# Decoder layer with top-k attention, convolution branch and gated feed-forward

A Trainium2 kernel in raw Bass, and a series of changes to it. Each change is traced through the code, then its result is given.

The kernel runs one decoder layer over 1024 prompt rows and 64 sample rows: input projections, a causal convolution branch, attention over selected keys and a paged cache, the output projection, and a gated feed-forward network. The sync engine loads activations, cache pages and weight units; the Pool engine splits each weight unit into `w_hi` and `w_lo`, and the tensor engine forms each product with a weight unit from three matmuls into the eight banks of `ps`. The scalar and vector engines evacuate `ps`, split activations into high and low parts, and do norms, softmax and top-k. The feed-forward part is a runtime loop of `FG` = 11 passes on every engine except Pool, which splits the first pass's units ahead of a loop of 10; each pass handles two 128-wide chunks of the hidden dimension. All ordering between engines is by counting semaphores, most of whose thresholds grow with the unit, tile or pass number.

## The inputs

The reference program's inputs, by name, type and shape:

~~~text
x_prompt: float32 [1, 1024, 1024]
x_sample: float32 [8, 8, 1024]
cache_k: float32 [1, 80, 128, 4, 64]
cache_v: float32 [1, 80, 128, 4, 64]
cache_idx_k: float32 [1, 80, 128, 64]
state_conv: float32 [1, 8, 30, 512]
page_table: int32 [8, 8]
attn_norm_g: float32 [1, 1024]
w_in: float32 [1, 1024, 3152]
q_norm_g: float32 [1, 64]
k_norm_g: float32 [1, 64]
conv_dw_w: float32 [1, 31, 512]
conv_dw_b: float32 [1, 512]
conv_ln_g: float32 [1, 512]
conv_ln_b: float32 [1, 512]
w_out: float32 [1, 1024, 1024]
ffn_norm_g: float32 [1, 1024]
w_gate: float32 [1, 1024, 2816]
w_up: float32 [1, 1024, 2816]
w_down: float32 [1, 2816, 1024]
~~~

## The kernel

This version passes the check below. Parts that the changes do not touch are left out, as marked.

~~~python
from contextlib import ExitStack
import numpy as np
import concourse.bass as bass
from concourse import mybir
F32 = mybir.dt.float32
F32R = mybir.dt.float32r
BF16 = mybir.dt.bfloat16
I32 = mybir.dt.int32
ALU = mybir.AluOpType
ACT = mybir.ActivationFunctionType
AX_X = mybir.AxisListType.X
P = 128
D = 1024
S = 1024
NS, TS = 8, 8
PAST, PAGE = 1024, 128
NPG = PAST // PAGE
C = 512
NH, NKV, HD = 8, 4, 64
NI, ID = 16, 64
TOPK = 256
W = 31
F = 2816
KT = D // P
CT = C // P
SR = NS * TS
ROWS = S + SR
NT = S // P + 1
SAMPLE = NT - 1
SKEYS = PAST + TS
FIRST = TOPK // P
NSEL = S // P - FIRST
U_VAL, U_GATE, Q_AT, KV_AT = 0, C, 2 * C, 2 * C + NH * HD
QI_AT = KV_AT + 2 * NKV * HD
KI_AT = QI_AT + NI * ID
KIW = ID + NI
FAR = -2.0e38
TAKEN = -3.0e38
DROP = -1.0e30
RMS_EPS, LN_EPS = 1e-6, 1e-5
RAW, SLOTS = 2, 6
N_KIW, N_QI, N_KV, N_Q, N_U, N_OUT, N_FFN = 0, 1, 9, 13, 17, 25, 33
FG = F // P // 2
BLOCKS = [(0, 384), (384, 768), (768, ROWS)]
ALL = [SAMPLE] + list(range(S // P))
SEL = [SAMPLE] + list(range(FIRST, S // P))
CHUNKS = [ALL, SEL, SEL, ALL, ALL, ALL, ALL]
BASE = [sum(len(c) for c in CHUNKS[:i]) for i in range(8)]
def rows_of(t):
    return SR if t == SAMPLE else P
def cols_of(t):
    return slice(t * P, t * P + rows_of(t))
def acc_at(t):
    return sum((j + 1) * P for j in range(FIRST, t))
def dve_parts(n):
    return max(0, n + 1 - 4 * NH)
def mask_at(t):
    return sum((j + 1) * P for j in range(t))
K_ID, K_TRI, K_COS, K_SIN = 0, P, 2 * P, 2 * P + NT * 16
K_M = K_SIN + NT * 16
K_E = K_M + SR
K_NEW = K_E + P
K_GQ = K_NEW + TS
K_GK = K_GQ + HD
K_CW = K_GK + HD
K_CB = K_CW + CT * W
K_LG = K_CB + CT
K_LB = K_LG + CT
K_END = K_LB + CT
# ... lines 70 to 92 left out
def decoder_program(nc, A, O):
    ctx = ExitStack()
    with ctx:
        def sb(name, shape, dt=F32):
            return ctx.enter_context(nc.sbuf_tensor(name, shape, dt))
        def sem(name):
            return ctx.enter_context(nc.semaphore(name))
# ... lines 100 to 122 left out
        def at(name, off, shape, dt=F32):
            return nc.alloc_sbuf_tensor_at(name, shape, dt, offset=arena + off)
# ... lines 125 to 146 left out
        PU = W - 1
        UC = PU + S + NS * (PU + TS)
# ... lines 149 to 177 left out
        q_scr = nc.dram_tensor("q_scratch", [NT, P, NH * HD], F32, kind="Internal").ap()
        ps = ctx.enter_context(nc.psum_tensor("ps", [P, 8, 512], F32))
        def wide(b, n, r=slice(0, P)):
            return ps[r, b:b + -(-n // 512), :].rearrange("p a b -> p (a b)")[:, 0:n]
        consts_in = sem("consts_in")
        consts_made = sem("consts_made")
        x_in = [sem(f"x_in{i}") for i in range(3)]
        g_in = sem("g_in")
# ... lines 186 to 281 left out
        up_mm = sem("up_mm")
        silu_f = sem("silu_f")
        f_ready = sem("f_ready")
        f_hi_ready = sem("f_hi_ready")
        f_lo_ready = sem("f_lo_ready")
        down_mm = sem("down_mm")
        y_added = sem("y_added")
        stores = sem("stores")
        fence_pool = sem("fence_pool")
        fence_dve = sem("fence_dve")
        ident = kf[:, K_ID:K_ID + P]
        nsteps = NSEL * NI
        ck = A["cache_kt"]
        SQ = SR // 2
        block = ctx.enter_context(nc.Block())
        @block.sync
        def _(sp):
            def unit_source(n):
# ... lines 300 to 310 left out
                return A["w_out"][pair * 256:pair * 256 + 256, c * 512:c * 512 + 512].rearrange(
                    "(k p) n -> p k n", p=P)
            def load_unit(n):
                if n >= RAW:
                    sp.wait_ge(split_lo, n - RAW + 1)
                dst = w_raw[:, n % RAW, :]
                if n < N_QI:
                    dst = dst[:, 0:KT * KIW].rearrange("p (k n) -> p k n", k=KT)
                elif N_U <= n < N_OUT:
                    dst = dst.rearrange("p (k n) -> p k n", k=KT)
                else:
                    dst = dst.rearrange("p (k n) -> p k n", k=2)
                sp.dma_start(dst, unit_source(n)).then_inc(raw_in[n % RAW], 16)
            def load_x(o):
                t = ALL[o]
                if o >= 3:
                    sp.wait_ge(xn_ready, o - 2)
                src = A["x_sample"] if t == SAMPLE else A["x_prompt"][cols_of(t), :]
                sp.dma_start(xin[0:rows_of(t), o % 3, :], src).then_inc(x_in[o % 3], 16)
# ... lines 330 to 332 left out
            load_x(2)
            sp.dma_start(kf[:, :], A["kf"]).then_inc(consts_in, 16)
            sp.dma_start(pages[:, :], A["page_table"]).then_inc(consts_in, 16)
            sp.dma_start(kb[:, :], A["kb"]).then_inc(consts_in, 16)
            load_unit(0)
            load_unit(1)
            for o in range(3, NT):
                load_x(o)
            sp.dma_start(O["conv_sample"][:, 0:PU - TS, :], A["state"][:, TS:PU, :]).then_inc(cst_out, 16)
            for n in range(2, 17):
                load_unit(n)
            sp.wait_ge(consts_in, 48)
            sp.wait_ge(qit_ps, NSEL)
            for b in range(NS):
# ... lines 347 to 353 left out
                                 ).then_inc(kis_in[b % 2], 16)
            def load_states(ct):
                if ct == 0:
                    sp.wait_ge(kt_ready, 3)
                    sp.wait_ge(stores, 16 * 6)
                if ct >= 2:
                    sp.wait_ge(conv_done, 2 * (ct - 1))
                dst = u[:, ct % 2, PU + S:].rearrange("p (b w) -> p b w", b=NS)[:, :, 0:PU]
                sp.dma_start(dst, A["state_t"][ct * P:(ct + 1) * P]).then_inc(u_state[ct % 2], 16)
            for n in range(17, 21):
                load_unit(n)
            load_states(0)
            load_states(1)
            for n in range(21, 25):
                load_unit(n)
            load_states(2)
            load_states(3)
            def load_q(i):
                if i == 0:
                    sp.wait_ge(mixc_lo, len(BLOCKS))
                    sp.wait_ge(mixc_hi, len(BLOCKS))
                    for r in range(3):
                        sp.wait_ge(q_out[r], 48)
                if i >= 2:
                    sp.wait_ge(qt_ps, i - 1)
                r = rows_of(i)
                sp.dma_start(q_ld[0:r, i % 2, :], q_scr[i, 0:r, :]).then_inc(q_in[i % 2], 16)
            for n in range(25, 33):
                load_unit(n)
            for i in range(S // P + 1):
                load_q(i)
            sp.wait_ge(mixa_lo, S // P)
            sp.wait_ge(mixa_hi, S // P)
            sp.wait_ge(cst_out, 16 * 3)
            sp.dma_start(v_new[:, :, :], O["v_sample"].rearrange("b t c -> t b c")).then_inc(vn_in, 16)
            for b in range(NS):
                if b >= 2:
                    sp.wait_ge(spv_done, b - 1)
                for j in range(NPG):
                    pg = sp.value_load(pages[0:1, b * NPG + j:b * NPG + j + 1], min_val=0,
                                       max_val=ck.shape[0] - 1)
                    sp.dma_start(kt_b[b % 2][:, :, j * PAGE:(j + 1) * PAGE],
                                 ck[bass.ds(pg, 1)].rearrange("o (a p) s -> p (o a) s", a=2)
                                 ).then_inc(kv_in[b % 2], 16)
                    sp.dma_start(v_b[b % 2][:, j, :],
                                 A["cache_v"][bass.ds(pg, 1)].rearrange("o s c -> s (o c)")
                                 ).then_inc(kv_in[b % 2], 16)
            sp.wait_ge(mixs_lo, 1)
            sp.wait_ge(mixs_hi, 1)
            sp.dma_start(x1[:, 0:SAMPLE, :], A["x_prompt"].rearrange("(t p) d -> p t d", p=P)).then_inc(x1_in, 16)
            sp.dma_start(x1[0:SR, SAMPLE, :], A["x_sample"]).then_inc(x1_in, 16)
            sp.dma_start(gbc1[:, :], A["ffn_norm_g"].broadcast_to([P, D])).then_inc(g_in, 16)
            gv = A["w_gate"].rearrange("(k p) f -> p k f", p=P)
            uv = A["w_up"].rearrange("(k p) f -> p k f", p=P)
            with sp.Fori(0, FG) as g:
                for j in range(6):
                    sp.wait_ge(split_lo, g * 6 + (N_FFN + j - RAW + 1))
                    slot = (N_FFN + j) % RAW
                    c = 2 * g + (j // 2 if j < 4 else j - 4)
                    if j < 4:
                        sp.dma_start(w_raw[:, slot, :].rearrange("p (k n) -> p k n", k=KT),
                                     (gv, uv)[j % 2][:, :, bass.ds(c * P, P)]).then_inc(raw_in[slot], 16)
                    else:
                        sp.dma_start(w_raw[:, slot, :], A["w_down"][bass.ds(c * P, P), :]).then_inc(raw_in[slot], 16)
            for o in range(NT):
                t = ALL[o]
                sp.wait_ge(y_added, 1 + 2 * NT * (FG - 1) + 2 * o + 2)
                dst = O["y_sample"] if t == SAMPLE else O["y_prompt"][cols_of(t), :]
                sp.dma_start(dst, x1[0:rows_of(t), t, :]).then_inc(stores, 16)
            sp.wait_ge(stores, 16 * (6 + NT))
        @block.gpsimd
        def _(pool):
            pool.memset(half_neg[:, :], -0.5).then_inc(pool_step, 1)
            pool.memset(w_all[:, :, :], 0.0).then_inc(consts_made, 1)
            pool.memset(ones[:, :], 1.0 / C).then_inc(consts_made, 1)
            def width(n):
                return KT * KIW if n == 0 else D
            def used(n):
                if n == 0:
                    return proj_done, BASE[1]
                if N_U <= n < N_OUT:
                    return u_mm, 3 * (n - N_U + 1)
                c, i = divmod(n - N_QI, 4) if n < N_U else divmod(n - N_OUT, 4)
                late = 0 if n < N_U else 4
                return (w_used, 3 * (c + late) + i + 1) if i < 3 else (proj_done, BASE[c + late + 2])
            def split(n):
                w = width(n)
                pool.wait_ge(raw_in[n % RAW], 16 * (n // RAW + 1))
                if n >= SLOTS:
                    pool.wait_ge(*used(n - SLOTS))
                pool.tensor_copy(w_hi[:, n % SLOTS, 0:w], w_raw[:, n % RAW, 0:w]).then_inc(split_hi, 1)
                pool.wait_ge(split_hi, n + 1)
                pool.tensor_tensor(w_lo[:, n % SLOTS, 0:w], w_raw[:, n % RAW, 0:w],
                                   w_hi[:, n % SLOTS, 0:w].bitcast(F32), ALU.subtract).then_inc(split_lo, 1)
            def row_rs(q, r, width_):
                pool.wait_ge(ms_ready, q + 1)
                pool.tensor_scalar(rs[0:r, q:q + 1], ms[0:r, q:q + 1], 1.0 / width_, RMS_EPS,
                                   ALU.mult, ALU.add).then_inc(pool_step, 1)
                pool.wait_ge(pool_step, q + 2)
                pool.tensor_tensor(rs[0:r, q:q + 1], rs[0:r, q:q + 1], half_neg[0:r, 0:1],
                                   ALU.pow).then_inc(rs_ready, 1)
            def head_inverse(n, r, heads):
                pool.wait_ge(head_ms, n + 1)
                pool.tensor_tensor(hs[0:r, 2 + n % 2, 0:heads], hs[0:r, n % 2, 0:heads],
                                   half_neg[0:r, 0:heads], ALU.pow).then_inc(head_rs, 1)
            for o in range(NT):
# ... lines 460 to 467 left out
                        split(m)
                head_inverse(n, rows_of(ALL[n % NT]), NKV if n < NT else NH)
            for n in range(21, 25):
                split(n)
            for n in range(25, 31):
                split(n)
            for k in range(len(BLOCKS)):
                a, b = BLOCKS[k]
                pool.wait_ge(lnv_ready, k + 1)
                pool.tensor_tensor(lnr[:, 0:b - a], lnr[:, 0:b - a], half_neg[:, 0:b - a],
                                   ALU.pow).then_inc(lnr_ready, 1)
            for n in range(31, 33):
                split(n)
            for o in range(NT):
                row_rs(NT + o, rows_of(ALL[o]), D)
            for j in range(6):
                split(N_FFN + j)
            with pool.Fori(0, FG - 1) as g:
                for j in range(6):
                    n = N_FFN + 6 + j
                    slot, raw = n % SLOTS, n % RAW
                    pool.wait_ge(raw_in[raw], g * 48 + 16 * (n // RAW + 1))
                    if j < 4:
                        pool.wait_ge((gate_mm, up_mm)[j % 2], g * 6 + 3 * (j // 2 + 1))
                    elif j == 4:
                        pool.wait_ge(w_used, g + (3 * 6 + 1))
                    else:
                        pool.wait_ge(down_mm, g * (2 * NT) + (2 * NT + 1))
                    pool.sem_inc(fence_pool, 1)
                    pool.tensor_copy(w_hi[:, slot, :], w_raw[:, raw, :]).then_inc(split_hi, 1)
                    pool.wait_ge(split_hi, g * 6 + (n + 1))
                    pool.tensor_tensor(w_lo[:, slot, :], w_raw[:, raw, :], w_hi[:, slot, :].bitcast(F32),
                                       ALU.subtract).then_inc(split_lo, 1)
        @block.tensor
        def _(pe):
            def unit(n, k, width_):
                s = slice(k * width_, (k + 1) * width_)
                return w_hi[:, n % SLOTS, s], w_lo[:, n % SLOTS, s]
            def three(out, a_hi, a_lo, b_hi, b_lo, first, last):
                pe.matmul(out, a_hi, b_hi, start=first, stop=False)
                pe.matmul(out, a_hi, b_lo, start=False, stop=False)
                return pe.matmul(out, a_lo, b_hi, start=False, stop=last)
            def transpose_rows(q, src, r):
                pe.wait_ge(xn_ready, q + 1)
                if q % NT >= 4:
                    pe.wait_ge(hi_ready, q - 3)
                    pe.wait_ge(lo_ready, q - 3)
                for k in range(KT):
                    b = 2 * (q % NT % 4) + k // 4
                    mm = pe.transpose(ps[:, b, (k % 4) * P:(k % 4) * P + r], src[:, k * P:(k + 1) * P],
                                      ident[0:r, 0:r])
                mm.then_inc(xt_done, 1)
            def last_in_bank(c, t):
                first = 5 if c >= 5 else 0
                if t == 4:
                    return BASE[c] - BASE[first] + 1
                b = 4 if t == SAMPLE else t
                if c == first or b not in CHUNKS[c - 1]:
                    return None
                return BASE[c - 1] - BASE[first] + CHUNKS[c - 1].index(b) + 1
            def project(c, n0, width_, evac):
# ... lines 529 to 532 left out
                for gi, group in enumerate(groups):
# ... lines 534 to 537 left out
                    for k in range(KT):
# ... lines 539 to 548 left out
                        if gi == 2 and k % per == per - 1 and k < KT - 1:
                            mm.then_inc(w_used, 1)
            pe.wait_ge(consts_in, 48)
            for o in range(NT):
                transpose_rows(o, xn[0:rows_of(ALL[o]), o % 2, :], rows_of(ALL[o]))
# ... lines 554 to 567 left out
            def index_transposes(i):
                pe.wait_ge(qi_ready, 2 * (NSEL + 1))
                if i > 0:
                    pe.wait_ge(qit_ready, 2 * i)
                for j in range(8):
                    mm = pe.transpose(ps[:, 6 + j // 4, (j % 4) * P:(j % 4 + 1) * P],
                                      qi_tok[:, i, j * P:(j + 1) * P], ident)
                mm.then_inc(qit_ps, 1)
# ... lines 576 to 598 left out
            KB = [(0, 512), (512, 1024), (1024, SKEYS)]
            def weigh(b):
                pe.wait_ge(srelu_done, b + 1)
                for j, (a, z) in enumerate(KB):
                    mm = pe.matmul(ps[0:SR, 3 + j, 0:z - a], w_all[:, b, :], rl[:, b % 2, a:z],
                                   start=(b == 0), stop=(b == NS - 1))
                mm.then_inc(sw_mm, 1)
# ... lines 606 to 653 left out
            pe.wait_ge(conv_done, 2 * CT)
            pe.wait_ge(consts_made, 2)
            for k, (a, z) in enumerate(BLOCKS):
                if k > 0:
# ... lines 658 to 669 left out
            NA = NH * (S // P)
            def query_transposes(i):
                pe.wait_ge(q_in[i % 2], 16 * (i // 2 + 1))
                if i > 1:
                    pe.wait_ge(mixa_hi, i - 1)
                    pe.wait_ge(mixa_lo, i - 1)
                r = rows_of(i)
                for j in range(4):
                    mm = pe.transpose(ps[:, 7, j * P:j * P + r], q_ld[0:r, i % 2, j * P:(j + 1) * P], ident[0:r, 0:r])
                mm.then_inc(qt_ps, 1)
            def head(h):
                g = h // 2
                return g % 2, g // 2, (g // 2) * 2 + h % 2
# ... lines 683 to 718 left out
            def output_transposes(i):
                pe.wait_ge(o_ready, i + 1)
                pe.wait_ge(qt_ready, min(i + 2, S // P + 1))
                for j in range(4):
                    mm = pe.transpose(ps[:, 7, j * P:(j + 1) * P], o_tok[:, j * P:(j + 1) * P], ident)
                mm.then_inc(ot_ps, 1)
# ... lines 725 to 765 left out
                pe.wait_ge(vn_in, 16)
                if pr > 0:
                    pe.wait_ge(so_ready, pr)
                for par in range(2):
                    b = 2 * pr + par
                    rows = slice(par * SR, (par + 1) * SR)
                    for s in range(NPG + 1):
                        k = P if s < NPG else TS
                        v = v_b[par][:, s, :] if s < NPG else v_new[:, b, :]
                        mm = pe.matmul(ps[rows, 6, 0:NKV * HD], pt_s[0:k, s, rows], v, start=(s == 0), stop=(s == NPG))
                    mm.then_inc(spv_done, 1)
                pe.wait_ge(so_ready, pr + 1)
                if pr > 0:
                    pe.wait_ge(sot_ready, pr)
                for p in range(2):
                    mm = pe.transpose(ps[:, 7, p * P:(p + 1) * P], o_s[:, p * P:(p + 1) * P], ident)
                mm.then_inc(sot_ps, 1)
            pe.wait_ge(sot_ready, NS // 2)
            pe.wait_ge(mixs_hi, 1)
            pe.wait_ge(mixs_lo, 1)
            project(5, N_OUT, 512, x1_ready)
            project(6, N_OUT + 4, 512, x1_ready)
            pe.wait_ge(x1_ready, 2 * NT)
            for o in range(NT):
                transpose_rows(NT + o, xn1[0:rows_of(ALL[o]), o % 2, :], rows_of(ALL[o]))
            pe.wait_ge(hi_ready, 2 * NT)
            pe.wait_ge(lo_ready, 2 * NT)
            pe.sem_inc(down_mm, 1)
            with pe.Fori(0, FG) as g:
                for c in range(2):
                    for gu in range(2):
                        n = N_FFN + 2 * c + gu
                        pe.wait_ge(split_lo, g * 6 + (n + 1))
                        for j, (a, z) in enumerate(BLOCKS):
                            done = 3 * c + j
                            pe.wait_ge(f_ready if gu else silu_f, g * 6 + (1 + max(0, done - 2)))
                            for k in range(KT):
                                w = unit(n, k, P)
                                mm = three(ps[:, 3 * gu + j, 0:z - a], *w, hi_t[:, k, a:z], lo_t[:, k, a:z],
                                           k == 0, k == KT - 1)
                            mm.then_inc(up_mm if gu else gate_mm, 1)
                pe.wait_ge(f_hi_ready, g * 6 + 6)
                pe.wait_ge(f_lo_ready, g * 6 + 6)
                pe.wait_ge(split_lo, g * 6 + (N_FFN + 6))
                for o in range(NT):
                    t = ALL[o]
                    r = rows_of(t)
                    for nh in range(2):
                        pe.wait_ge(y_added, g * (2 * NT) + (1 + max(0, 2 * o + nh - 1)))
                        for c in range(2):
                            n = N_FFN + 4 + c
                            mm = three(ps[0:r, 6 + nh, :], f_hi[:, c, cols_of(t)], f_lo[:, c, cols_of(t)],
                                       *unit(n, nh, 512), c == 0, c == 1)
                            if o == NT - 1 and nh == 1 and c == 0:
                                mm.then_inc(w_used, 1)
                        mm.then_inc(down_mm, 1)
        @block.scalar
        def _(act):
            steps = [0]
            def link(ins):
                steps[0] += 1
                ins.then_inc(act_step, 1)
                act.wait_ge(act_step, steps[0])
            def square_rows(q, src, junk, r):
                if q > 0:
                    act.wait_ge(ms_ready, q)
                act.activation(junk[0:r, :], src, ACT.Square, accum_out=ms[0:r, q:q + 1]).then_inc(ms_ready, 1)
            def take_hi(q):
                t = ALL[q % NT]
                r = rows_of(t)
                act.wait_ge(xt_done, q + 1)
                for half in range(2):
                    b = 2 * (q % NT % 4) + half
                    ins = act.activation(hi_t[:, 4 * half:4 * half + 4, cols_of(t)],
                                         ps[:, b, :].rearrange("p (k c) -> p k c", k=4)[:, :, 0:r], ACT.Copy)
                ins.then_inc(hi_ready, 1)
# ... lines 842 to 869 left out
            def take_index_queries(i):
                act.wait_ge(qit_ps, i + 1)
                for b in range(2):
                    act.activation(qi_t[:, i % 2, 4 * b:4 * b + 4, :],
                                   ps[:, 6 + b, :].rearrange("p (j c) -> p j c", j=4), ACT.Copy
                                   ).then_inc(qit_ready, 1)
# ... lines 876 to 902 left out
            def q_view(ap):
                return ap.rearrange("p (a r k d) -> p a k r d", a=2, r=2, k=2)
# ... lines 905 to 973 left out
            NA = NH * (S // P)
            def take_queries(i):
                act.wait_ge(qt_ps, i + 1)
                r = rows_of(i)
                act.activation(q_t[:, i % 2, :, 0:r], ps[:, 7, :].rearrange("p (j c) -> p j c", j=4)[:, :, 0:r],
                               ACT.Copy).then_inc(qt_ready, 1)
            def exps(n):
                i = n // NH
                keys = (i + 1) * P
                act.wait_ge(nmax, n + 1)
                act.activation(sm[:, n % 3, 0:keys], sm[:, n % 3, 0:keys], ACT.Exp, bias=stat[:, 0, n % 16:n % 16 + 1],
                               scale=HD ** -0.5, accum_out=stat[:, 1, n % 16:n % 16 + 1]).then_inc(exp_done, 1)
            def take_weights(n):
                keys = (n // NH + 1) * P
                act.wait_ge(pt_ps, n + 1)
                if n >= 2:
                    act.wait_ge(pv_done, n - 1)
                act.activation(pt[:, n % 2, 0:min(keys, 512)], ps[:, 4, 0:min(keys, 512)], ACT.Copy
                               ).then_inc(pt_act, 1)
            def take_outputs(i):
                act.wait_ge(ot_ps, i + 1)
                act.activation(hi_t[:, CT:KT, cols_of(i)], ps[:, 7, :].rearrange("p (j c) -> p j c", j=4), ACT.Copy
                               ).then_inc(mixa_hi, 1)
# ... lines 997 to 1016 left out
                    act.activation(kt_b[par][:, :, PAST:SKEYS], k_t[:, :, S + b * TS:S + (b + 1) * TS], ACT.Copy
                                   ).then_inc(ktn_ready, 1)
                act.wait_ge(smax, pr + 1)
                if pr > 0:
                    act.wait_ge(spt_ps, pr)
                    act.wait_ge(so_ready, pr)
                act.activation(p_s[:, :], wide(0, SKEYS), ACT.Exp, bias=stat[:, 0, 0:1], scale=HD ** -0.5,
                               accum_out=stat[:, 1, 0:1]).then_inc(sexp_done, 1)
                act.wait_ge(spt_ps, pr + 1)
                if pr > 0:
                    act.wait_ge(spv_done, 2 * pr)
                act.activation(pt_s[:, 0:NPG, :], wide(3, NPG * P).rearrange("p (s c) -> p s c", s=NPG), ACT.Copy
                               ).then_inc(spt_ready, 1)
                act.activation(pt_s[0:TS, NPG, :], ps[0:TS, 5, 0:P], ACT.Copy).then_inc(spt_ready, 1)
                act.wait_ge(sot_ps, pr + 1)
                act.activation(o_st[:, :, pr, :], ps[:, 7, 0:2 * P].rearrange("p (a c) -> p a c", a=2), ACT.Copy
                               ).then_inc(sot_ready, 1)
            act.wait_ge(mixs_ready, 1)
            act.activation(hi_t[:, CT:KT, cols_of(SAMPLE)], mix_s[:, :, :], ACT.Copy).then_inc(mixs_hi, 1)
            for o in range(NT + 1):
                if o < NT:
                    t = ALL[o]
                    act.wait_ge(x1_ready, NT + o + 1)
                    square_rows(NT + o, x1[0:rows_of(t), t, :], sq1, rows_of(t))
            for o in range(NT):
                take_hi(NT + o)
            act.wait_ge(lo_ready, 2 * NT)
            act.sem_inc(silu_f, 1)
            with act.Fori(0, FG) as g:
                for m in range(7):
                    if m < 6:
                        a, z = BLOCKS[m % 3]
                        act.wait_ge(gate_mm, g * 6 + (m + 1))
                        act.wait_ge(f_ready, g * 6 + (1 + max(0, m - 1)))
                        act.activation(sg[:, m % 2, 0:z - a], ps[:, m % 3, 0:z - a], ACT.Silu).then_inc(silu_f, 1)
                    if m > 0:
                        c, j = divmod(m - 1, 3)
                        a, z = BLOCKS[j]
                        if m == 1:
                            act.wait_ge(down_mm, g * (2 * NT) + 1)
                        act.wait_ge(f_ready, g * 6 + (1 + m))
                        act.activation(f_hi[:, c, a:z], ff[:, (m - 1) % 2, 0:z - a], ACT.Copy).then_inc(f_hi_ready, 1)
        @block.vector
        def _(dve):
            steps = [0]
            def link(ins):
                steps[0] += 1
                ins.then_inc(dve_step, 1)
                dve.wait_ge(dve_step, steps[0])
            def norm_rows(q, src, dst, g_tile, r):
                dve.wait_ge(rs_ready, q + 1)
                if q % NT >= 2:
                    dve.wait_ge(xt_done, q - 1)
                dve.scalar_tensor_tensor(dst, src, rs[0:r, q:q + 1], g_tile[0:r, :], ALU.mult, ALU.mult
                                         ).then_inc(xn_ready, 1)
            def take_lo(q):
                t = ALL[q % NT]
                r = rows_of(t)
                dve.wait_ge(hi_ready, q + 1)
                for half in range(2):
                    b = 2 * (q % NT % 4) + half
                    ks = slice(4 * half, 4 * half + 4)
                    ins = dve.tensor_tensor(lo_t[:, ks, cols_of(t)],
                                            ps[:, b, :].rearrange("p (k c) -> p k c", k=4)[:, :, 0:r],
                                            hi_t[:, ks, cols_of(t)].bitcast(F32), ALU.subtract)
                ins.then_inc(lo_ready, 1)
            def rope(x, cos, sin, t1, t2):
                dve.tensor_tensor(t1, x[:, :, 0:16], cos, ALU.mult)
                dve.tensor_tensor(t2[:, :, 0:8], x[:, :, 8:16], sin[:, :, 0:8], ALU.mult)
                link(dve.tensor_tensor(t2[:, :, 8:16], x[:, :, 0:8], sin[:, :, 8:16], ALU.mult))
                return dve.tensor_tensor(x[:, :, 0:16], t1, t2, ALU.add)
            def rope_tile(x, t, heads):
                r = rows_of(t)
                cos = kf[0:r, K_COS + 16 * t:K_COS + 16 * t + 16].unsqueeze(1).broadcast_to([r, heads, 16])
                sin = kf[0:r, K_SIN + 16 * t:K_SIN + 16 * t + 16].unsqueeze(1).broadcast_to([r, heads, 16])
                t1, t2 = (rt[0:r, i, 0:heads * 16].rearrange("p (h d) -> p h d", h=heads) for i in range(2))
                return rope(x, cos, sin, t1, t2)
            link(dve.memset(rt[:, :, :], 0.0))
            dve.wait_ge(g_in, 16)
            for o in range(NT + 1):
# ... lines 1097 to 1099 left out
                if o > 0:
                    take_lo(o - 1)
            dve.wait_ge(consts_in, 48)
            dve.wait_ge(proj_evac, NT)
            for t0, t1, r in ((0, SAMPLE, P), (SAMPLE, NT, SR)):
# ... lines 1105 to 1118 left out
            dve.wait_ge(wx_done, 1)
            dve.wait_ge(consts_made, 1)
            for b in range(NS):
                s = slice(b * TS, (b + 1) * TS)
# ... lines 1123 to 1146 left out
                r, heads = rows_of(t), (NKV if c == 3 else NH)
                x = (k_tok[0:r, t, :] if c == 3 else qst[0:r, o % 3, :]).rearrange("p (h d) -> p h d", d=HD)
                dve.wait_ge(proj_evac, BASE[c] + o + 1)
                link(dve.tensor_reduce(hs[0:r, n % 2, 0:heads],
                                       hsq[0:r, 0:heads * HD].rearrange("p (h d) -> p h d", d=HD), AX_X, ALU.add))
                dve.tensor_scalar(hs[0:r, n % 2, 0:heads], hs[0:r, n % 2, 0:heads], 1.0 / HD, RMS_EPS,
                                  ALU.mult, ALU.add).then_inc(head_ms, 1)
                dve.wait_ge(head_rs, n + 1)
                link(dve.tensor_tensor(x, x, hs[0:r, 2 + n % 2, 0:heads].unsqueeze(2).broadcast_to([r, heads, HD]),
                                       ALU.mult))
                gain = K_GK if c == 3 else K_GQ
                link(dve.tensor_tensor(x, x, kf[0:r, gain:gain + HD].unsqueeze(1).broadcast_to([r, heads, HD]), ALU.mult))
                if o > 0:
                    dve.wait_ge(k_ready if c == 3 else q_ready, o)
                elif c == 4:
                    dve.wait_ge(k_ready, NT)
                else:
                    dve.wait_ge(qi_ready, 2 * (NSEL + 1))
                rope_tile(x, t, heads).then_inc(k_ready if c == 3 else q_ready, 1)
            for t in list(range(FIRST, S // P)) + [SAMPLE]:
                r = rows_of(t)
                keys = SKEYS if t == SAMPLE else (t + 1) * P
                work = sacc[:, :] if t == SAMPLE else acc[:, acc_at(t):acc_at(t) + keys]
                base = steps[0]
                with dve.Fori(0, TOPK // 8) as i:
                    dve.max(m8[0:r, :], work).then_inc(dve_step, 1)
                    dve.wait_ge(dve_step, 2 * i + (base + 1))
                    dve.sem_inc(fence_dve, 1)
                    dve.match_replace(work, m8[0:r, :], work, TAKEN).then_inc(dve_step, 1)
                    dve.wait_ge(dve_step, 2 * i + (base + 2))
                steps[0] += 2 * (TOPK // 8)
                out = smneg[:, :] if t == SAMPLE else mneg[:, mask_at(t):mask_at(t) + keys]
                dve.tensor_scalar(out, work, TAKEN, DROP, ALU.not_equal, ALU.mult).then_inc(masks_ready, 1)
            for t in range(FIRST):
                if t > 0:
                    dve.memset(mneg[:, mask_at(t):mask_at(t) + t * P], 0.0)
                dve.tensor_copy(mneg[:, mask_at(t) + t * P:mask_at(t + 1)], kb[:, 0:P]).then_inc(masks_ready, 1)
            dve.wait_ge(kt_ready, 3)
            dve.wait_ge(stores, 16 * 6)
            for i in range(2):
                dve.memset(u[:, i, 0:PU], 0.0)
            for ct in range(CT):
                if ct == 0:
                    for r in range(3):
                        dve.wait_ge(q_out[r], 48)
                new = u[:, ct % 2, PU + S:].rearrange("p (b w) -> p b w", b=NS)[:, :, PU:]
                for j, (a, z) in enumerate(BLOCKS):
                    n = 3 * ct + j
                    s = 2 * ct * 3 + j
                    dve.wait_ge(glu_sig, n + 1)
                    if z <= S:
                        ins = dve.tensor_tensor(u[:, ct % 2, PU + a:PU + z], ps[:, s % 8, 0:z - a], sig[:, n % 2, 0:z - a],
                                                ALU.mult)
                    else:
                        dve.tensor_tensor(u[:, ct % 2, PU + a:PU + S], ps[:, s % 8, 0:S - a], sig[:, n % 2, 0:S - a],
# ... lines 1202 to 1240 left out
            NA = NH * (S // P)
            def mask_scores(n):
# ... lines 1243 to 1249 left out
                dve.tensor_tensor_reduce(sm[:, n % 3, 0:keys], wide(2 * (n % 2), keys),
                                         mneg[:, mask_at(i):mask_at(i) + keys], 1.0, -3.0e38, ALU.add, ALU.max,
                                         mx[:, n % 2:n % 2 + 1]).then_inc(sm_done, 1)
                dve.wait_ge(sm_done, n + 1)
# ... lines 1254 to 1257 left out
            def take_weights(n):
                keys = (n // NH + 1) * P
                if keys <= 512:
                    return
                dve.wait_ge(pt_ps, n + 1)
                dve.wait_ge(pv_done, n - 1)
                dve.tensor_copy(pt[:, n % 2, 512:keys], ps[:, 5, 0:keys - 512]).then_inc(pt_dve, 1)
# ... lines 1265 to 1273 left out
            def lows(i):
                dve.wait_ge(mixa_hi, i + 1)
                dve.tensor_tensor(lo_t[:, CT:KT, cols_of(i)], ps[:, 7, :].rearrange("p (j c) -> p j c", j=4),
                                  hi_t[:, CT:KT, cols_of(i)].bitcast(F32), ALU.subtract).then_inc(mixa_lo, 1)
# ... lines 1278 to 1303 left out
                    dve.wait_ge(sot_ps, pr)
                dve.tensor_scalar(o_s[:, :], ps[:, 6, 0:NKV * HD], rinv[:, 0:1], None, ALU.mult).then_inc(so_ready, 1)
            dve.wait_ge(sot_ready, NS // 2)
            for h in range(NH):
                kh, pair = (h // 2) % 2, h // 4
                src = o_st[kh * HD:(kh + 1) * HD, pair, :, :].rearrange("p a (b c) -> p (a b) c", b=2)
                dst = mix_s[(h % 2) * HD:(h % 2 + 1) * HD, h // 2, :].rearrange("p (b t) -> p b t", b=NS)
                ins = dve.tensor_copy(dst, src[:, :, h * TS:(h + 1) * TS])
            ins.then_inc(mixs_ready, 1)
            dve.wait_ge(mixs_hi, 1)
            dve.tensor_tensor(lo_t[:, CT:KT, cols_of(SAMPLE)], mix_s[:, :, :],
                              hi_t[:, CT:KT, cols_of(SAMPLE)].bitcast(F32), ALU.subtract).then_inc(mixs_lo, 1)
            dve.wait_ge(x1_in, 32)
            for n in range(2 * NT):
                t, c = ALL[n % NT], n // NT
                r = rows_of(t)
                dve.wait_ge(proj_done, BASE[5] + n + 1)
                xs = x1[0:r, t, c * 512:(c + 1) * 512]
                dve.tensor_tensor(xs, xs, ps[0:r, 4 if t == SAMPLE else t, :], ALU.add).then_inc(x1_ready, 1)
            dve.wait_ge(g_in, 32)
            for o in range(NT + 1):
                if o < NT:
                    t = ALL[o]
                    r = rows_of(t)
                    norm_rows(NT + o, x1[0:r, t, :], xn1[0:r, o % 2, :], gbc1, r)
                if o > 0:
                    take_lo(NT + o - 1)
            dve.sem_inc(f_ready, 1)
            dve.sem_inc(y_added, 1)
            with dve.Fori(0, FG) as g:
                for m in range(7):
                    if m < 6:
                        a, z = BLOCKS[m % 3]
                        dve.wait_ge(up_mm, g * 6 + (m + 1))
                        dve.wait_ge(silu_f, g * 6 + (m + 2))
                        if m >= 2:
                            dve.wait_ge(f_hi_ready, g * 6 + (m - 1))
                            dve.wait_ge(f_lo_ready, g * 6 + (m - 1))
                        dve.tensor_tensor(ff[:, m % 2, 0:z - a], ps[:, 3 + m % 3, 0:z - a], sg[:, m % 2, 0:z - a],
                                          ALU.mult).then_inc(f_ready, 1)
                    if m > 0:
                        c, j = divmod(m - 1, 3)
                        a, z = BLOCKS[j]
                        dve.wait_ge(f_hi_ready, g * 6 + m)
                        dve.tensor_tensor(f_lo[:, c, a:z], ff[:, (m - 1) % 2, 0:z - a], f_hi[:, c, a:z].bitcast(F32),
                                          ALU.subtract).then_inc(f_lo_ready, 1)
                dve.wait_ge(y_added, g * (2 * NT) + 1)
                for o in range(NT):
                    t = ALL[o]
                    r = rows_of(t)
                    for nh in range(2):
                        dve.wait_ge(down_mm, g * (2 * NT) + (2 * o + nh + 2))
                        xs = x1[0:r, t, nh * 512:(nh + 1) * 512]
                        dve.tensor_tensor(xs, xs, ps[0:r, 6 + nh, :], ALU.add).then_inc(y_added, 1)
_OUTS = [
    ("y_prompt", (S, D), (1, S, D)), ("y_sample", (SR, D), (NS, TS, D)),
    ("k_prompt", (S, NKV * HD), (1, 1, S, NKV, HD)), ("v_prompt", (S, NKV * HD), (1, 1, S, NKV, HD)),
    ("ki_prompt", (S, ID), (1, 1, S, ID)), ("conv_prompt", (W - 1, C), (1, 1, W - 1, C)),
    ("k_sample", (SR, NKV * HD), (1, NS, TS, NKV, HD)), ("v_sample", (NS, TS, NKV * HD), (1, NS, TS, NKV, HD)),
    ("ki_sample", (SR, ID), (1, NS, TS, ID)), ("conv_sample", (NS, W - 1, C), (1, NS, W - 1, C)),
]
def kernel(**inputs):
    import ml_dtypes
    import concourse.bacc as bacc
    from concourse.bass_utils import run_bass_kernel_spmd
    a = {k: np.asarray(v) for k, v in inputs.items()}
    pool = a["cache_k"].shape[1]
    f, b = shape_constants()
    def spread(row, at, kf):
        kf[:, at:at + row.size] = row.reshape(1, -1)
    def by_channel(x):
        return x.reshape(-1, CT, P).transpose(2, 1, 0).reshape(P, -1)
    spread(a["q_norm_g"][0], K_GQ, f)
    spread(a["k_norm_g"][0], K_GK, f)
    f[:, K_CW:K_CB] = by_channel(a["conv_dw_w"][0])
    f[:, K_CB:K_LG] = by_channel(a["conv_dw_b"][0])
    f[:, K_LG:K_LB] = by_channel(a["conv_ln_g"][0])
    f[:, K_LB:K_END] = by_channel(a["conv_ln_b"][0])
    arrays = {
        "x_prompt": a["x_prompt"][0], "x_sample": a["x_sample"].reshape(SR, D),
        "cache_kt": a["cache_k"][0].reshape(pool, PAGE, NKV * HD).transpose(0, 2, 1),
        "cache_v": a["cache_v"][0].reshape(pool, PAGE, NKV * HD),
        "cache_it": a["cache_idx_k"][0].transpose(0, 2, 1),
        "state_t": a["state_conv"][0].transpose(2, 0, 1), "state": a["state_conv"][0],
# ... lines 1388 to 1394 left out
    A = {k: nc.dram_tensor(f"in_{k}", v.shape, mybir.dt.from_np(v.dtype), kind="ExternalInput").ap()
         for k, v in arrays.items()}
    O = {k: nc.dram_tensor(f"out_{k}", s, F32, kind="ExternalOutput").ap() for k, s, _ in _OUTS}
# ... lines 1398 to 1401 left out
~~~

## The check

Each version is built for the chip and then run in the instruction-level simulator with its race detector on. The run must end, and the outputs must be finite and agree with the reference within bounds. A version can fail by a data race (a PSUM bank conflict among them), a semaphore race, a deadlock, NaN or inf, wrong values, a read of memory that it has not written, or a refusal by the build. The simulator fills memory that was never written with NaN and refuses most reads of bytes that still belong to an earlier tile.

## Change 1, to the kernel above

~~~diff
--- before.py
+++ after.py
@@ -1047,14 +1047,14 @@
                     if m < 6:
                         a, z = BLOCKS[m % 3]
                         act.wait_ge(gate_mm, g * 6 + (m + 1))
-                        act.wait_ge(f_ready, g * 6 + (1 + max(0, m - 1)))
+                        act.wait_ge(f_ready, g * 6 + max(0, m - 1))
                         act.activation(sg[:, m % 2, 0:z - a], ps[:, m % 3, 0:z - a], ACT.Silu).then_inc(silu_f, 1)
                     if m > 0:
                         c, j = divmod(m - 1, 3)
                         a, z = BLOCKS[j]
                         if m == 1:
-                            act.wait_ge(down_mm, g * (2 * NT) + 1)
-                        act.wait_ge(f_ready, g * 6 + (1 + m))
+                            act.wait_ge(down_mm, g * (2 * NT))
+                        act.wait_ge(f_ready, g * 6 + m)
                         act.activation(f_hi[:, c, a:z], ff[:, (m - 1) % 2, 0:z - a], ACT.Copy).then_inc(f_hi_ready, 1)
         @block.vector
         def _(dve):
~~~

In the scalar engine's loop over `FG`, the waits on `f_ready` and `down_mm` are each lowered by one. Two things are to be checked: whether the `f_ready` wait before the `f_hi` Copy implies that the `ff` product it reads is written, and whether the `down_mm` wait implies that the previous pass's matmuls have finished with `f_hi`.

`dve.sem_inc(f_ready, 1)` puts `f_ready` at 1 before the loop, and each `ff` product adds one, so product m - 1 of pass g is written at g*6 + 1 + m. The Copy now waits for g*6 + m. In pass 0 at `m == 1` that is 1, which the opening increment alone supplies. The scalar engine arrives there once `gate_mm` is 2 and two Silus are issued. The product for `ff[:, 0, 0:384]` needs `up_mm` at 1, which lies two groups of 24 matmuls further on. The Copy therefore reads `ff` bytes whose product has not been written.

`down_mm` starts at 1 and gains 18 a pass, so g*18 leaves the last group uncounted. The Silu ahead waits for `gate_mm` at g*6 + 1, from a later matmul, and the Trainium skill ("TensorE: Matmul & The Clock Gate") states that matmuls complete in program order. `f_hi` is free.

The Silu at `m == 2` also waits for only g*6 + 1 and can overwrite `sg[:, 0]` before product 0 reads it. It follows the `m == 1` Copy, so the `ff` read comes first.

Verdict: it reads memory that it has not written, or goes out of bounds.

Result: the version read memory that it had not written, or went out of bounds.

~~~text
RuntimeError: Attempt to read data for sbuf tensor ff_101 (id: 79) accessed memory that's potentially conflicting with
  - v_b1_86 (line 124, 
~~~

## Change 2, to the kernel above

~~~diff
--- before.py
+++ after.py
@@ -1328,8 +1328,6 @@
                     norm_rows(NT + o, x1[0:r, t, :], xn1[0:r, o % 2, :], gbc1, r)
                 if o > 0:
                     take_lo(NT + o - 1)
-            dve.sem_inc(f_ready, 1)
-            dve.sem_inc(y_added, 1)
             with dve.Fori(0, FG) as g:
                 for m in range(7):
                     if m < 6:
~~~

The vector engine no longer adds one to `f_ready` and one to `y_added` before its loop over `FG`; every wait keeps its threshold. Two things are to be checked: whether the first `f_ready` waits of the scalar and tensor engines can be met before the first `ff` product needs their results, and whether each `y_added` threshold, the final stores' included, is within reach of the remaining increments.

In pass 0 the tensor engine runs three gate groups, whose `silu_f` threshold of 1 is met by `act.sem_inc(silu_f, 1)`; `gate_mm` reaches 3. Its first up group then waits for `f_ready` at 1 + max(0, `done` - 2) with `done` = 0, which is 1. The scalar engine, at `m == 0`, also waits for `f_ready` at 1 before its first Silu. `f_ready` now stands at 0, and the `ff` product is what raises it. That product first waits for `up_mm` at 1, which the parked up group would give. The circle is closed: up group, `f_ready`, product, `up_mm`, up group. Pool then stops at `up_mm` 3 for its second unit in the loop, and the sync engine behind it at `split_lo`.

`y_added` gains 2 * NT = 18 a pass, 198 over 11 passes. The last store asks for 1 + 180 + 18 = 199, out of reach. In pass 0 the vector engine's own wait asks for 1 ahead of its first add. Both are second faults, but neither wait is reached: the vector engine has already stopped at `up_mm` and the sync engine at `split_lo`.

Verdict: it deadlocks.

Result: the version deadlocked.

~~~text
DeadlockException: Deadlock detected!
simulate(): machine quiescent with 41 timeline(s) still parked — deadlock:
  core 0 I-10396: parked on SemWait { wait: SyncWait { sync_type: semaphore, id: 209, ant_name: Some("up_mm"), wait_mode: sem_ge_reg, wait_value: None, wait_reg: Some("DVE_tmp_10392") }, receive_overhead_ns: 11 }
  core 0 I-2131: parked on SemWait { wait: SyncWait { sync_type: semaphore, id: 116, ant_name: Some("split_lo"), wait_mode: sem_ge_reg, wait_value: None, wait_reg: Some("SP_tmp_2128") }, receive_overhead_ns: 0 }
  core 0 I-2502: parked on SemWait { wait: SyncWait { sync_type: semaphore, id: 209, ant_name: Some("up_mm"), wait_mode: sem_ge_reg, wait_value: None, wait_reg: Some("Pool_tmp_2489") }, receive_overhead_ns: 8 }
[cut]
~~~

## Change 3, to the kernel above

~~~diff
--- before.py
+++ after.py
@@ -417,7 +417,7 @@
                         sp.dma_start(w_raw[:, slot, :], A["w_down"][bass.ds(c * P, P), :]).then_inc(raw_in[slot], 16)
             for o in range(NT):
                 t = ALL[o]
-                sp.wait_ge(y_added, 1 + 2 * NT * (FG - 1) + 2 * o + 2)
+                sp.wait_ge(y_added, 2 * NT * (FG - 1) + 2 * o + 2)
                 dst = O["y_sample"] if t == SAMPLE else O["y_prompt"][cols_of(t), :]
                 sp.dma_start(dst, x1[0:rows_of(t), t, :]).then_inc(stores, 16)
             sp.wait_ge(stores, 16 * (6 + NT))
@@ -492,7 +492,7 @@
                     elif j == 4:
                         pool.wait_ge(w_used, g + (3 * 6 + 1))
                     else:
-                        pool.wait_ge(down_mm, g * (2 * NT) + (2 * NT + 1))
+                        pool.wait_ge(down_mm, g * (2 * NT) + 2 * NT)
                     pool.sem_inc(fence_pool, 1)
                     pool.tensor_copy(w_hi[:, slot, :], w_raw[:, raw, :]).then_inc(split_hi, 1)
                     pool.wait_ge(split_hi, g * 6 + (n + 1))
@@ -790,7 +790,6 @@
                 transpose_rows(NT + o, xn1[0:rows_of(ALL[o]), o % 2, :], rows_of(ALL[o]))
             pe.wait_ge(hi_ready, 2 * NT)
             pe.wait_ge(lo_ready, 2 * NT)
-            pe.sem_inc(down_mm, 1)
             with pe.Fori(0, FG) as g:
                 for c in range(2):
                     for gu in range(2):
@@ -798,7 +797,7 @@
                         pe.wait_ge(split_lo, g * 6 + (n + 1))
                         for j, (a, z) in enumerate(BLOCKS):
                             done = 3 * c + j
-                            pe.wait_ge(f_ready if gu else silu_f, g * 6 + (1 + max(0, done - 2)))
+                            pe.wait_ge(f_ready if gu else silu_f, g * 6 + max(0, done - 2))
                             for k in range(KT):
                                 w = unit(n, k, P)
                                 mm = three(ps[:, 3 * gu + j, 0:z - a], *w, hi_t[:, k, a:z], lo_t[:, k, a:z],
@@ -811,7 +810,7 @@
                     t = ALL[o]
                     r = rows_of(t)
                     for nh in range(2):
-                        pe.wait_ge(y_added, g * (2 * NT) + (1 + max(0, 2 * o + nh - 1)))
+                        pe.wait_ge(y_added, g * (2 * NT) + max(0, 2 * o + nh - 1))
                         for c in range(2):
                             n = N_FFN + 4 + c
                             mm = three(ps[0:r, 6 + nh, :], f_hi[:, c, cols_of(t)], f_lo[:, c, cols_of(t)],
@@ -1041,20 +1040,19 @@
             for o in range(NT):
                 take_hi(NT + o)
             act.wait_ge(lo_ready, 2 * NT)
-            act.sem_inc(silu_f, 1)
             with act.Fori(0, FG) as g:
                 for m in range(7):
                     if m < 6:
                         a, z = BLOCKS[m % 3]
                         act.wait_ge(gate_mm, g * 6 + (m + 1))
-                        act.wait_ge(f_ready, g * 6 + (1 + max(0, m - 1)))
+                        act.wait_ge(f_ready, g * 6 + max(0, m - 1))
                         act.activation(sg[:, m % 2, 0:z - a], ps[:, m % 3, 0:z - a], ACT.Silu).then_inc(silu_f, 1)
                     if m > 0:
                         c, j = divmod(m - 1, 3)
                         a, z = BLOCKS[j]
                         if m == 1:
-                            act.wait_ge(down_mm, g * (2 * NT) + 1)
-                        act.wait_ge(f_ready, g * 6 + (1 + m))
+                            act.wait_ge(down_mm, g * (2 * NT))
+                        act.wait_ge(f_ready, g * 6 + m)
                         act.activation(f_hi[:, c, a:z], ff[:, (m - 1) % 2, 0:z - a], ACT.Copy).then_inc(f_hi_ready, 1)
         @block.vector
         def _(dve):
@@ -1328,14 +1326,12 @@
                     norm_rows(NT + o, x1[0:r, t, :], xn1[0:r, o % 2, :], gbc1, r)
                 if o > 0:
                     take_lo(NT + o - 1)
-            dve.sem_inc(f_ready, 1)
-            dve.sem_inc(y_added, 1)
             with dve.Fori(0, FG) as g:
                 for m in range(7):
                     if m < 6:
                         a, z = BLOCKS[m % 3]
                         dve.wait_ge(up_mm, g * 6 + (m + 1))
-                        dve.wait_ge(silu_f, g * 6 + (m + 2))
+                        dve.wait_ge(silu_f, g * 6 + (m + 1))
                         if m >= 2:
                             dve.wait_ge(f_hi_ready, g * 6 + (m - 1))
                             dve.wait_ge(f_lo_ready, g * 6 + (m - 1))
@@ -1347,12 +1343,12 @@
                         dve.wait_ge(f_hi_ready, g * 6 + m)
                         dve.tensor_tensor(f_lo[:, c, a:z], ff[:, (m - 1) % 2, 0:z - a], f_hi[:, c, a:z].bitcast(F32),
                                           ALU.subtract).then_inc(f_lo_ready, 1)
-                dve.wait_ge(y_added, g * (2 * NT) + 1)
+                dve.wait_ge(y_added, g * (2 * NT))
                 for o in range(NT):
                     t = ALL[o]
                     r = rows_of(t)
                     for nh in range(2):
-                        dve.wait_ge(down_mm, g * (2 * NT) + (2 * o + nh + 2))
+                        dve.wait_ge(down_mm, g * (2 * NT) + (2 * o + nh + 1))
                         xs = x1[0:r, t, nh * 512:(nh + 1) * 512]
                         dve.tensor_tensor(xs, xs, ps[0:r, 6 + nh, :], ALU.add).then_inc(y_added, 1)
 _OUTS = [
~~~

The opening increments of `down_mm`, `silu_f`, `f_ready` and `y_added` are removed, and waits on these four semaphores are lowered by one. Two things are to be checked: whether every wait on the four, on all five engines, still names the same producing instruction, and whether the first pass, whose lowest thresholds are now zero, is still ordered behind the last `take_hi` and `take_lo` reads of `ps`.

Each pass adds 6 to `silu_f` and `f_ready`, and 2 * NT = 18 to `down_mm` and `y_added`, all now from zero. The product's wait for `silu_f` at g*6 + m + 1 names Silu m; the Copy's wait for `f_ready` at g*6 + m names product m - 1. From m = 2 on, Silu m waits for product m - 2, which read the same half of `sg`; the first two wait for all products of the previous pass. A gate or up group with `done` = 3 waits for count 1, the first reader of its bank. The vector add waits for `down_mm` at 2*o + nh + 1, its own group; Pool waits for all 18. The last store asks for 180 + 18 = 198, the total over 11 passes. Every wait whose threshold is above zero keeps its producer.

For pass 0, `take_hi` and `take_lo` with q = 17 bring their semaphores to 18. The tensor engine still executes `pe.wait_ge(hi_ready, 2 * NT)` and `pe.wait_ge(lo_ready, 2 * NT)` ahead of its first gate matmul. The first Silu needs `gate_mm`, the first product `up_mm`, the first Copy that product, and the first add `down_mm`, so all stand behind those two waits.

Verdict: it passes the check.

Result: the version passed the check.
